# Decode attention on cached keys and values: scores and value products as column-tiled, zero-padded matmuls

A Trainium2 kernel in raw Bass, reviewed for correctness before it was run.

## The reference

~~~python
import jax, jax.numpy as jnp
from jax import lax
import numpy as np
D_MODEL = 1024
BATCH = 1
SEQ = 1024
DEPTH = 1
DEC_BATCH = 8
DEC_SEQ = 1
PAST_LEN = 2048
PAGE_SIZE = 128
N_HEADS = 16
HEAD_DIM = 64
N_KV_HEADS = 4
GROUP = N_HEADS // N_KV_HEADS
ATTN_WIDTH = N_HEADS * HEAD_DIM
KV_WIDTH = N_KV_HEADS * HEAD_DIM
WINDOW = 128
ATTN_BLOCK = WINDOW
ATTN_SCALE = HEAD_DIM ** -0.5
NEG_BIG = -1e30
SGU_CHUNK = 128
SGU_WIDTH = D_MODEL
SGU_GROUPS = 8
SGU_GROUP_DIM = SGU_WIDTH // SGU_GROUPS
D_FF = 4 * D_MODEL
EPS = 1e-6
IN_SIZES = (SGU_WIDTH, SGU_WIDTH, ATTN_WIDTH, KV_WIDTH, KV_WIDTH, D_MODEL, D_MODEL)
IN_WIDTH = sum(IN_SIZES)
IN_OFFSETS = tuple(int(o) for o in np.cumsum(IN_SIZES)[:-1])
kernel_name = "hybrid_gated_sgu_swa_decoder_step"
def rmsnorm(x, g):
    xf = x.astype(jnp.float32)
    y = xf * lax.rsqrt(jnp.mean(xf * xf, axis=-1, keepdims=True) + EPS)
    return (y * g.astype(jnp.float32)).astype(x.dtype)
def alibi_slopes():
    h = jnp.arange(1, N_HEADS + 1, dtype=jnp.float32)
    return jnp.exp2(-8.0 * h / N_HEADS)
def in_proj(x, ln1_g, w_in):
    xn = rmsnorm(x, ln1_g)
    h = xn @ w_in
    u, v, q, k, va, ga, gb = jnp.split(h, IN_OFFSETS, axis=-1)
    u = jax.nn.gelu(u)
    v = jax.nn.gelu(v)
    lead = x.shape[:-1]
    q = q.reshape(lead + (N_KV_HEADS, GROUP, HEAD_DIM))
    k = k.reshape(lead + (N_KV_HEADS, HEAD_DIM))
    va = va.reshape(lead + (N_KV_HEADS, HEAD_DIM))
    return u, v, q, k, va, ga, gb
def sink_attend(q, k, v, dist, valid, sinks, slopes):
    s = jnp.einsum('...qhgd,...shd->...hgqs', q, k).astype(jnp.float32) * ATTN_SCALE
    s = s - slopes.reshape(N_KV_HEADS, GROUP, 1, 1) * dist.astype(jnp.float32)
    s = jnp.where(valid, s, NEG_BIG)
    sink = jnp.broadcast_to(sinks.astype(jnp.float32).reshape(N_KV_HEADS, GROUP, 1, 1), s.shape[:-1] + (1,))
    p = jax.nn.softmax(jnp.concatenate([s, sink], axis=-1), axis=-1)[..., :-1]
    return jnp.einsum('...hgqs,...shd->...qhgd', p.astype(v.dtype), v)
def swa_prompt(q, k, v, sinks, slopes):
    B, T = q.shape[0], q.shape[1]
    nb = T // ATTN_BLOCK
    qb = q.reshape(B, nb, ATTN_BLOCK, N_KV_HEADS, GROUP, HEAD_DIM)
    kb = k.reshape(B, nb, ATTN_BLOCK, N_KV_HEADS, HEAD_DIM)
    vb = v.reshape(B, nb, ATTN_BLOCK, N_KV_HEADS, HEAD_DIM)
    prev = lambda a: jnp.concatenate([jnp.zeros_like(a[:, :1]), a[:, :-1]], axis=1)
    kband = jnp.concatenate([prev(kb), kb], axis=2)
    vband = jnp.concatenate([prev(vb), vb], axis=2)
    qi = jnp.arange(ATTN_BLOCK)[:, None] + ATTN_BLOCK
    kj = jnp.arange(2 * ATTN_BLOCK)[None, :]
    diff = qi - kj
    blk = jnp.arange(nb)[:, None, None]
    key_ok = (blk * ATTN_BLOCK + kj[None] - ATTN_BLOCK) >= 0
    valid = (((diff >= 0) & (diff <= WINDOW))[None] & key_ok)[:, None, None]
    o = sink_attend(qb, kband, vband, diff, valid, sinks, slopes)
    w = min(WINDOW, T)
    return o.reshape(B, T, ATTN_WIDTH), k[:, T - w:], v[:, T - w:]
def swa_sample(q, k, v, cache_k, cache_v, sinks, slopes):
    T = q.shape[1]
    w_buf = cache_k.shape[1]
    kf = jnp.concatenate([cache_k, k], axis=1)
    vf = jnp.concatenate([cache_v, v], axis=1)
    diff = (jnp.arange(T)[:, None] + w_buf) - jnp.arange(w_buf + T)[None, :]
    valid = (diff >= 0) & (diff <= WINDOW)
    o = sink_attend(q, kf, vf, diff, valid, sinks, slopes)
    return o.reshape(q.shape[0], T, ATTN_WIDTH), kf[:, T:], vf[:, T:]
def causal_mix_matrix(sgu_w):
    mask = jnp.tril(jnp.ones((SGU_CHUNK, SGU_CHUNK), dtype=bool))
    return sgu_w * mask.astype(sgu_w.dtype)
def sgu_prompt(u, v, g, sgu_w, sgu_b):
    B, T, _ = v.shape
    nc = T // SGU_CHUNK
    vn = rmsnorm(v, g).reshape(B, nc, SGU_CHUNK, SGU_GROUPS, SGU_GROUP_DIM)
    mixed = jnp.einsum('gts,bcsgd->bctgd', causal_mix_matrix(sgu_w), vn) + sgu_b.T[None, None, :, :, None]
    return u * mixed.reshape(B, T, SGU_WIDTH)
def sgu_sample(u, v, g, sgu_w, sgu_b):
    Bd, T, _ = v.shape
    vn = rmsnorm(v, g)
    vg = vn.reshape(Bd, T, SGU_GROUPS, SGU_GROUP_DIM)
    w = causal_mix_matrix(sgu_w)[:, :T, :T]
    mixed = jnp.einsum('gts,bsgd->btgd', w, vg) + sgu_b[:, :T].T[None, :, :, None]
    return u * mixed.reshape(Bd, T, SGU_WIDTH), vn
def merge_and_ffn(x, a, b, ga, gb, w_oa, w_ob, w_out, ln2_g, w_up, w_down):
    h = jax.nn.sigmoid(ga) * (a @ w_oa) + jax.nn.sigmoid(gb) * (b @ w_ob)
    x = x + h @ w_out
    xn = rmsnorm(x, ln2_g)
    return x + jnp.square(jax.nn.relu(xn @ w_up)) @ w_down
def setup_inputs(seed: int = 0) -> dict:
    key = jax.random.key(seed)
    ks = jax.random.split(key, 20)
    nrm = lambda k, shape, scale: jax.random.normal(k, shape, jnp.float32) * scale
    gain = lambda k, shape: 1.0 + nrm(k, shape, 0.02)
    cache_shape = (DEPTH, DEC_BATCH, WINDOW, N_KV_HEADS, HEAD_DIM)
    return {
        "x_prompt": nrm(ks[0], (BATCH, SEQ, D_MODEL), 1.0),
        "x_sample": nrm(ks[1], (DEC_BATCH, DEC_SEQ, D_MODEL), 1.0),
        "cache_k_win": nrm(ks[2], cache_shape, 1.0),
        "cache_v_win": nrm(ks[3], cache_shape, 1.0),
        "ln1_g": gain(ks[4], (DEPTH, D_MODEL)),
        "w_in": nrm(ks[5], (DEPTH, D_MODEL, IN_WIDTH), D_MODEL ** -0.5),
        "sgu_norm_g": gain(ks[6], (DEPTH, SGU_WIDTH)),
        "sgu_w": nrm(ks[7], (DEPTH, SGU_GROUPS, SGU_CHUNK, SGU_CHUNK), 0.5 * SGU_CHUNK ** -0.5),
        "sgu_b": 1.0 + nrm(ks[8], (DEPTH, SGU_GROUPS, SGU_CHUNK), 0.1),
        "attn_sinks": nrm(ks[9], (DEPTH, N_HEADS), 1.0),
        "w_oa": nrm(ks[10], (DEPTH, SGU_WIDTH, D_MODEL), SGU_WIDTH ** -0.5),
        "w_ob": nrm(ks[11], (DEPTH, ATTN_WIDTH, D_MODEL), ATTN_WIDTH ** -0.5),
        "w_out": nrm(ks[12], (DEPTH, D_MODEL, D_MODEL), D_MODEL ** -0.5),
        "ln2_g": gain(ks[13], (DEPTH, D_MODEL)),
        "w_up": nrm(ks[14], (DEPTH, D_MODEL, D_FF), D_MODEL ** -0.5),
        "w_down": nrm(ks[15], (DEPTH, D_FF, D_MODEL), D_FF ** -0.5),
        "lnf_g": gain(ks[16], (D_MODEL,)),
    }
def reference(x_prompt, x_sample, cache_k_win, cache_v_win, ln1_g, w_in, sgu_norm_g, sgu_w, sgu_b,
              attn_sinks, w_oa, w_ob, w_out, ln2_g, w_up, w_down, lnf_g):
    slopes = alibi_slopes().astype(jnp.float32)
    xp, xs = x_prompt, x_sample
    kp_l, vp_l, ks_l, vs_l, sv_l = [], [], [], [], []
    for l in range(DEPTH):
        u, v, q, k, va, ga, gb = in_proj(xp, ln1_g[l], w_in[l])
        a = sgu_prompt(u, v, sgu_norm_g[l], sgu_w[l], sgu_b[l])
        b, kw, vw = swa_prompt(q, k, va, attn_sinks[l], slopes)
        xp = merge_and_ffn(xp, a, b, ga, gb, w_oa[l], w_ob[l], w_out[l], ln2_g[l], w_up[l], w_down[l])
        kp_l.append(kw)
        vp_l.append(vw)
        u, v, q, k, va, ga, gb = in_proj(xs, ln1_g[l], w_in[l])
        a, vrows = sgu_sample(u, v, sgu_norm_g[l], sgu_w[l], sgu_b[l])
        b, kw, vw = swa_sample(q, k, va, cache_k_win[l], cache_v_win[l], attn_sinks[l], slopes)
        xs = merge_and_ffn(xs, a, b, ga, gb, w_oa[l], w_ob[l], w_out[l], ln2_g[l], w_up[l], w_down[l])
        ks_l.append(kw)
        vs_l.append(vw)
        sv_l.append(vrows)
    y_prompt = rmsnorm(xp, lnf_g)
    y_sample = rmsnorm(xs, lnf_g)
    new_k_win_prompt = jnp.stack(kp_l)
    new_v_win_prompt = jnp.stack(vp_l)
    new_k_win_sample = jnp.stack(ks_l)
    new_v_win_sample = jnp.stack(vs_l)
    new_sgu_v_sample = jnp.stack(sv_l)
    return (y_prompt, y_sample, new_k_win_prompt, new_v_win_prompt, new_k_win_sample, new_v_win_sample, new_sgu_v_sample)
_drawn_inputs = setup_inputs
def setup_inputs(seed=0):
    import zlib
    import numpy as np
    out = dict(_drawn_inputs(seed))
    spreads = {}
    factors = {'ln1_g': 2.717, 'sgu_norm_g': 19.523, 'ln2_g': 3.099, 'lnf_g': 23.461, 'attn_sinks': 5.943}
    for name, (base, spread) in spreads.items():
        noise = np.random.default_rng([zlib.crc32(name.encode()), seed]).standard_normal(out[name].shape)
        drawn = base * np.exp(spread * noise) if base else spread * noise
        out[name] = __import__('jax').numpy.asarray(drawn.astype(out[name].dtype))
    for name, factor in factors.items():
        out[name] = (out[name] * factor).astype(out[name].dtype)
    return out
~~~

## The kernel before

This version passed the check below.

Parts that the change does not touch are left out, as marked.

~~~python
from contextlib import ExitStack
import concourse.bass as bass
from concourse import mybir
from concourse.alu_op_type import AluOpType as ALU
F32 = mybir.dt.float32
F32R = mybir.dt.float32r
ACT = mybir.ActivationFunctionType
ds = bass.ds
class Chain:
    def __init__(self, eng, sem):
        self.eng, self.sem, self.n, self.local, self.outer = eng, sem, 0, 0, []
    def link(self, instruction):
        instruction.then_inc(self.sem, 1)
        self.local += 1
        self.eng.wait_ge(self.sem, self.n + self.local)
    def enter(self, i, per):
        self.outer.append((self.n + self.local, per))
        self.n, self.local = self.n + self.local + i * per, 0
    def leave(self, turns):
        before, per = self.outer.pop()
        assert self.local == per, self.local
        self.n, self.local = before + turns * per, 0
def build_trunk(nc, x_prompt, x_sample, cache_k, cache_v, ln1_g, w_in, sgu_norm_g, sgu_w, sgu_b,
                sinks, w_oa, w_ob, w_out, ln2_g, w_up, w_down, lnf_g,
                y_prompt, y_sample, k_win_p, v_win_p, k_win_s, v_win_s, sgu_v_s, x_keep, xn_keep, h_keep, rs_keep):
    P = 128
    SEQ, D = x_prompt.shape[1], x_prompt.shape[2]
    NB = x_sample.shape[0]
    T = SEQ + NB
    NT = 3
    TN = T // NT
    KT = D // P
    NBLK = SEQ // P
    NTOK = NBLK + 1
    W, NG, HD = cache_k.shape[2], cache_k.shape[3], cache_k.shape[4]
    H = sinks.shape[1]
    HPG = H // NG
    GS = sgu_w.shape[1]
    NC = w_up.shape[2] // D
    EPS = 1e-6
    SCALE = float(HD) ** -0.5
    ROWS = [P] * NBLK + [NB]
    assert T == NT * TN and TN <= 512 and W == P and HD == 64 and HPG == 4 and GS == KT and NB * H == P
    OU, OV, OQ = 0, D, 2 * D
    OK = OQ + H * HD
    OVA = OK + NG * HD
    OGA = OVA + NG * HD
    OGB = OGA + D
    w_in, w_oa, w_ob, w_out = w_in[0], w_oa[0], w_ob[0], w_out[0]
    w_up, w_down = w_up[0], w_down[0]
    JA = 0
    JB = JA + 3 * NG
    JW = JB + KT
    NS = (JB + 3) * NT
    NU = NG * NBLK
    assert NBLK == 8 and KT == 8 and NT == 3 and NG % 2 == 0
    with ExitStack() as ctx:
# ... lines 58 to 70 left out
        ACTB = KT * T * 4
# ... lines 72 to 91 left out
        o = 4 * (HPG + 2) * T + 8 * NBLK * HD
        assert o + 4 * T <= ACTB
        kv_t0 = place("kv_t0", [P, T], F32, r_2 + o)
        p_t = place("p_t", [P, 2, HPG, P], F32, r_3 + o)
        YS = 4
        gate_b = place("gate_b", [P, KT, T], F32, r_2)
        mix = place("mix", [P, KT, T], F32, r_2)
        res = place("res", [P, KT, T], F32, r_2)
        x_t = place("x_t", [P, KT, T], F32, r_3)
        y_t = place("y_t", [P, YS, D], F32, r_3)
        CB = NB * NG * HD * 4
        ck = place("ck", [P, NB, NG * HD], F32, r_3)
        cv = place("cv", [P, NB, NG * HD], F32, r_3 + CB)
        ck_t = place("ck_t", [P, 2, NG, P], F32, r_3 + 2 * CB)
        o = r_3 + 2 * CB + 8 * NG * P
        st_sb = place("st_sb", [P, P], F32, o)
        prod_t = place("prod_t", [HD, NB, H], F32, o + 512)
        dbias = place("dbias", [P, W + 1], F32, o + 1024)
        dprob = place("dprob", [P, W + 2], F32, o + 1024 + 544)
        q_two = place("q_two", [P, NB, NG // 2, 2 * HPG], F32, o + 2112)
        dp_t = place("dp_t", [P, NB, H], F32, o + 2624)
        dself = place("dself", [P, P], F32, o + 3136)
        d_o = place("d_o", [HD, NB, H], F32, o + 3648)
        assert o + 4160 <= r_3 + 8 * KT // 2 * T // 2 + 4 * (KT // 2 * P) * 4 + 4 * P
        r_raw, r_whi, r_wlo = (region(2 * KT * P * 4) for _ in range(3))
        raw = place("raw", [P, 2, KT, P], F32, r_raw)
        w_hi = place("w_hi", [P, 2, KT, P], F32R, r_whi)
        w_lo = place("w_lo", [P, 2, KT, P], F32R, r_wlo)
        kv_raw = place("kv_raw", [P, KT, P], F32, r_whi)
        HT = T // 2
        HN = HT // 2
        MH = KT // 2
        MW = MH * P
        wbuf = [place(f"wbuf{n}", [P, MH, MW], F32, at_) for n, at_ in enumerate(
            (r_3 + 8 * MH * HT + 4 * MH * MW + 4 * NB * HPG, r_3 + 8 * MH * HT, r_0b, r_0b + 4 * MH * MW, r_raw))]
        t_0 = place("t_0", [P, MH, HT], F32, r_0b + 8 * MH * MW)
        t_1 = place("t_1", [P, MH, HT], F32, r_0b + 8 * MH * MW + 4 * MH * HT)
# ... lines 129 to 146 left out
        gw = place("gw", [P, KT], F32, r_dec)
        wt00 = place("wt00", [P, GS], F32, r_dec + 4 * NB * H)
        r_s = region(4 * T + 8 * MH * HT)
        dist8 = place("dist8", [P, 2 * P], F32, r_s)
        abias = place("abias", [P, HPG, 2 * P], F32, r_s + 1024)
        SW = 2 * P + 1
        prob = place("prob", [P, 2, HPG, SW], F32, r_s + 1024 + 8 * HPG * P)
        o = r_s + 1024 + 8 * HPG * P + 8 * HPG * SW
        kv_t = [kv_t0, place("kv_t1", [P, T], F32, o)]
        kv_tail = place("kv_tail", [P, 2, 2 * HD], F32, o + 4 * T)
        assert o + 4 * T + 16 * HD <= at[0]
        wt = place("wt", [P, GS, P], F32, r_s)
        sgu_raw = place("sgu_raw", [P, GS, P], F32, r_s + 4 * T)
        rstd_b = place("rstd_b", [P, T], F32, r_s)
        xp_hi = [place(f"xp_hi{n}", [P, MH, HT], F32R, at_) for n, at_ in enumerate((r_3, r_s + 4 * T))]
        xp_lo = [place(f"xp_lo{n}", [P, MH, HT], F32R, at_ + 4 * MH * HT) for n, at_ in enumerate((r_3, r_s + 4 * T))]
        tmp = place("tmp", [P, D], F32, o)
        XS, XB = 5, 4 * KT * P
        assert 4 * D + 3 * XB <= 4 * HPG * T and 2 * XB <= 8 * HPG * SW
        xg = [place(f"xg{n}", [P, KT, P], F32, at_) for n, at_ in enumerate(
            [r_2 + 4 * D + XB * n for n in range(3)] + [r_s + 1024 + 8 * HPG * P + XB * n for n in range(2)])]
        ps = ctx.enter_context(nc.psum_tensor("ps", [P, 8, 512], F32))
        def pset(s, rows=slice(0, P)):
            return ps[rows, 3 * s:3 * s + 3, 0:TN]
        KA = KT // 2
        def kv_part(n):
            return ps[:, (7, 1, 5)[n], 0:3 * P if n < 2 else 2 * P + NB]
# ... lines 174 to 182 left out
        def sem(name):
            return ctx.enter_context(nc.semaphore(name))
# ... lines 185 to 194 left out
        xg_done, xn_ready, xhi_done, xn_done = sem("xg_done"), sem("xn_ready"), sem("xhi_done"), sem("xn_done")
        abias_ready = sem("abias_ready")
        kv_turned, v_moved, tail_ready, tail_out = sem("kv_turned"), sem("v_moved"), sem("tail_ready"), sem("tail_out")
        scores_ready, scores_masked = sem("scores_ready"), sem("scores_masked")
        exp_done, rden_done, probs_ready, probs_turned = sem("exp_done"), sem("rden_done"), sem("probs_ready"), sem("probs_turned")
        pt_a, pt_v = sem("pt_a"), sem("pt_v")
        pv_done = sem("pv_done")
        o_moved = sem("o_moved")
        ck_in, cv_in, dk_turned, dk_moved, dst_ready = sem("ck_in"), sem("cv_in"), sem("dk_turned"), sem("dk_moved"), sem("dst_ready")
        dst_done = sem("dst_done")
        dst_moved, dprod_ready, ds_ready, dmasked, dexp = sem("dst_moved"), sem("dprod_ready"), sem("ds_ready"), sem("dmasked"), sem("dexp")
        dprobs, dp_turned, dp_moved, dpv_done, do_ready, db_ready = (sem(n) for n in ("dprobs", "dp_turned", "dp_moved", "dpv_done", "do_ready", "db_ready"))
        dbias_ready, q_two_zero, q_two_ready = sem("dbias_ready"), sem("q_two_zero"), sem("q_two_ready")
        nsink_ready = sem("nsink_ready")
        sgu_in, sgu_masked, wt_turned, wt_ready = sem("sgu_in"), sem("sgu_masked"), sem("wt_turned"), sem("wt_ready")
        gain_in = sem("gain_in")
        gate_ready, vt_turned, v_rstd, vn_ready, mixed, mix_ready = (sem(n) for n in ("gate_ready", "vt_turned", "v_rstd", "vn_ready", "mixed", "mix_ready"))
        vs_stored = sem("vs_stored")
        vsq_ready, vsq_added, vss_ready, vvar_ready, vs_ready, vsq_all = (sem(n) for n in ("vsq_ready", "vsq_added", "vss_ready", "vvar_ready", "vs_ready", "vsq_all"))
        xn_kept = [sem(f"xn_kept{n}") for n in range(XS)]
        kv_in, kv_done = sem("kv_in"), sem("kv_done")
        xn_in = {(kh, th): sem(f"xn_in{kh}{th}") for kh in range(2) for th in range(2)}
# ... lines 217 to 235 left out
        NM = 6 + 2 * NC
        HALVES = 14 * NM
        G_OB, G_V, G_U, G_GA, G_OA, G_OUT, G_UP = range(7)
# ... lines 239 to 298 left out
        OUT_AT = ((0, 0), (0, 0), (0, 1), (1, 1), (1, 0), (1, 1), (0, 1))
        C_ORDER = ((0, 0), (1, 0), (1, 1), (0, 1))
        C_LAST = (1, 4, 5, 6)
# ... lines 302 to 309 left out
        FIN = {4: (0,), 5: (1,), 10: (2,), 11: (3,), 12: (4,), 13: (5, 6)}
        FIN_UP = {6: (0,), 7: (1,), 10: (2,), 11: (3,), 12: (4,), 13: (5, 6)}
# ... lines 312 to 320 left out
        def _(sp):
# ... lines 322 to 327 left out
            sp.dma_start(x_stage[0:NB, NBLK, :], x_sample[:, 0, :]).then_inc(x_in[NBLK], 16)
            def load(j, s, two):
                sp.wait_ge(w_split, j + 1)
                for dst, src in two:
# ... lines 332 to 389 left out
            for g in range(NM):
                for w in range(14):
# ... lines 392 to 439 left out
                    if g == G_V and w == 10:
                        sp.wait_ge(xp_split, 2 * (7 * G_V + 6))
                        sp.dma_start(gv_row[0:NB, :], sgu_norm_g.to_broadcast([NB, D])).then_inc(gain_in, 16)
                        sp.dma_start(bb[:, :, :].rearrange("p g t -> p (g t)"),
                                     sgu_b.rearrange("a g t -> a (g t)").to_broadcast([P, GS * P])).then_inc(gain_in, 16)
            sp.wait_ge(xp_split, 2 * 7 * (NM - 1))
            sp.dma_start(gf_row[:, :], lnf_g.rearrange("(a n) -> a n", a=1).to_broadcast([P, D])).then_inc(gf_in, 16)
# ... lines 447 to 453 left out
            sp.wait_ge(win_stored, 32)
            sp.wait_ge(tail_out, 64 * NG)
        @block.gpsimd
        def _(pool):
# ... lines 458 to 495 left out
            chain.link(nc.gpsimd.affine_select(out=dist8[:, :], in_=dist8[:, :], compare_op=ALU.is_ge,
                                               fill=-1e34, base=0, pattern=[[1, 2 * P]], channel_multiplier=-1))
            nc.gpsimd.memset(dstat[:, 0:1], 0.0).then_inc(const_ready, 1)
            def unit(u, slot, b):
                lo = P if b == 0 else 0
                pool.wait_ge(rden_done, u + 1)
                p = prob[:, slot, :, lo:2 * P]
                nc.gpsimd.tensor_tensor(p, p, rden[:, slot, :].unsqueeze(2).to_broadcast([P, HPG, 2 * P - lo]),
                                        ALU.mult).then_inc(probs_ready, 1)
            pool.wait_ge(nsink_ready, 1)
            def bias(g):
                nc.gpsimd.tensor_copy(nsink_g[:, :], nsink[:, g * HPG:(g + 1) * HPG])
                nc.gpsimd.tensor_tensor(
                    abias[:, :, :], dist8[:, :].unsqueeze(1).to_broadcast([P, HPG, 2 * P]),
                    slopes[:, g * HPG:(g + 1) * HPG].unsqueeze(2).to_broadcast([P, HPG, 2 * P]),
                    ALU.mult).then_inc(abias_ready, 1)
            bias(0)
            for u in range(NU):
                if u % NBLK == NBLK - 1 and u + 1 < NU:
                    pool.wait_ge(scores_masked, HPG * (u + 1))
                    bias(u // NBLK + 1)
                unit(u, u % 2, u % NBLK)
            pool.wait_ge(pv_done, NU)
            nc.gpsimd.memset(q_two[:, :, :, :], 0.0).then_inc(q_two_zero, 1)
            nc.gpsimd.iota(dbias[:, :], pattern=[[8, W + 1]], base=-8 * W, channel_multiplier=0,
                           allow_small_or_imprecise_dtypes=True).then_inc(dbias_ready, 1)
            pool.wait_ge(sgu_in, 16)
            nc.gpsimd.affine_select(out=sgu_raw[:, :, :], in_=sgu_raw[:, :, :], compare_op=ALU.is_ge, fill=0.0,
                                    base=0, pattern=[[0, GS], [-1, P]], channel_multiplier=1).then_inc(sgu_masked, 1)
            def buffer(g, name):
                return wbuf[roles(g)[name]][:, :, :]
            def add_s3(g):
                pool.wait_ge(*wb_loads(g, "21"))
# ... lines 529 to 542 left out
            def add_square(m):
# ... lines 544 to 546 left out
                acc = sq_acc[:, :, 0:HT]
                nc.gpsimd.tensor_tensor(acc, acc, square_at(m), ALU.add).then_inc(sq_added, 1)
            def add_h(m):
                pool.wait_ge(h_kept[m // 2], 2 * 16)
# ... lines 551 to 565 left out
            def add_square_v(n, into, m):
# ... lines 567 to 569 left out
                acc = c_half(sq_v, into)
                nc.gpsimd.tensor_tensor(acc, acc, c_half(sq_v, m), ALU.add).then_inc(vsq_added, 1)
            def rsqrt_v(n, t0, t1):
                pool.wait_ge(vvar_ready, n)
                nc.gpsimd.tensor_tensor(rstd[:, t0:t1], var[:, t0:t1], mhalf[:, t0:t1], ALU.pow).then_inc(v_rstd, 1)
            add_s1(G_V)
            add_square_v(0, 0, 1)
# ... lines 577 to 579 left out
            pool.wait_ge(vsq_added, 3)
            nc.gpsimd.tensor_tensor(sq_v[:, 0, 0:HT], sq_v[:, 0, 0:HT], sq_v[:, 1, 0:HT], ALU.add).then_inc(vsq_added, 1)
            add_square_v(4, 4, 5)
            rsqrt_v(1, 0, 4)
# ... lines 584 to 591 left out
            for g in range(G_U, NM):
# ... lines 593 to 605 left out
                if g == G_OUT:
                    for m in (1, 2, 3):
                        add_square(m)
                    pool.wait_ge(sq_added, 3)
                    nc.gpsimd.tensor_tensor(sq_acc[:, 0, 0:HT], sq_acc[:, 0, 0:HT], sq_acc[:, 1, 0:HT], ALU.add).then_inc(sq_added, 1)
                    add_s3(G_UP)
                    add_s2(G_UP)
                    pool.wait_ge(var_ready, 1)
                    nc.gpsimd.tensor_tensor(rstd[:, :], var[:, :], mhalf[:, :], ALU.pow).then_inc(rs_ready, 1)
            for t in range(NTOK):
                r = ROWS[t]
# ... lines 617 to 621 left out
        def _(act):
            def copy(dst, src):
                return nc.scalar.activation(dst, src, ACT.Copy)
            def copy_scaled(dst, src, scale):
# ... lines 626 to 630 left out
            def w_high(j):
# ... lines 632 to 634 left out
                elif j > 2:
                    act.wait_ge(job_done, j)
                copy(w_hi[:, j % 2], raw[:, j % 2]).then_inc(w_hi_ready, 1)
            def high(t):
                r = ROWS[t]
                act.wait_ge(xn_ready, t + 1)
                copy(xn_hi[:, :, toks(t)], xg[t % XS][:, :, 0:r]).then_inc(xhi_done, 1)
            for t in range(NTOK):
                r = ROWS[t]
# ... lines 644 to 648 left out
                act.wait_ge(xt_done, t + 1)
                copy(x_t[:, 0:KA, toks(t)], turned(t)[:, 0:KA, 0:r]).then_inc(xt_moved, 1)
                if t >= 2:
                    high(t - 2)
# ... lines 653 to 658 left out
            def bank_high(n):
# ... lines 660 to 667 left out
                if j >= JB:
                    copy(gate_b[:, j - JB, cols], ps[:, b, 0:TN]).then_inc(bank_hi if n < NS else gate_free, 1)
                    return
                par, pair = j // 3 % 2, j % 3 - 1
# ... lines 672 to 687 left out
            def move_pt(u):
                act.wait_ge(probs_turned, u + 1)
                if u >= 1:
                    act.wait_ge(pv_done, u)
                copy(p_t[:, 1, :, :], ps[:, 4 + 2 * (u % 2), :].rearrange("p (h q) -> p h q", h=HPG)).then_inc(pt_a, 1)
            def out(u):
                g, b = u // NBLK, u % NBLK
# ... lines 695 to 707 left out
            for u in range(NU):
# ... lines 709 to 719 left out
                if b == 3:
                    act.wait_ge(tail_ready, g * 2 + 2)
                    for kv, (wp, ws) in enumerate(((k_win_p, k_win_s), (v_win_p, v_win_s))):
                        act.dma_start(ws[0, :, W - 1].rearrange("b g d -> b (g d)")[:, g * HD:(g + 1) * HD],
                                      kv_tail[0:NB, 1, kv * HD:(kv + 1) * HD]).then_inc(tail_out, 16)
# ... lines 725 to 729 left out
            act.wait_ge(pv_done, NU)
            act.dma_start(ck[:, :, :], cache_k[0].rearrange("b w g d -> w b (g d)")).then_inc(ck_in, 16)
            act.dma_start(cv[:, :, :], cache_v[0].rearrange("b w g d -> w b (g d)")).then_inc(cv_in, 16)
            act.dma_start(sgu_raw[:, :, :], sgu_w[0].rearrange("g t s -> t g s")).then_inc(sgu_in, 16)
            w_high(JB + 4)
            bank_high(NS)
            bank_high(NS + 1)
            for n in range(NB // 2):
                act.wait_ge(dk_turned, n + 1)
                if n >= 2:
                    act.wait_ge(dst_done, n - 1)
                copy(ck_t[:, n % 2, :, :], ps[:, 6 + n % 2, :].rearrange("p (g w) -> p g w", g=NG)).then_inc(dk_moved, 1)
                bank_high(NS + 2 + n)
                if n == 0:
                    w_high(JB + 5)
            w_high(JB + 6)
            bank_high(NS + 6)
            act.wait_ge(dmasked, 1)
            nc.scalar.activation(dprob[:, :], dprob[:, :], ACT.Exp, scale=-1.0, bias=dstat[:, 0:1],
                                 accum_out=dstat[:, 1:2]).then_inc(dexp, 1)
            bank_high(NS + 7)
            bank_high(NS + 8)
# ... lines 752 to 754 left out
            def w_high_piece(h):
# ... lines 756 to 761 left out
                else:
                    act.wait_ge({3: s3_in, 5: s1_in, 6: s4_in}[i], 16 * (g + 1))
                copy(wp_hi[:, h % 2], w_source(g, i, q)).then_inc(wp_hi_ready, 1)
            def x_high(n, half):
                g, i = n // 7, n % 7
                if n == 1:
                    act.wait_ge(tail_out, 64 * NG)
                elif n > 1:
                    act.wait_ge(prod_done, 4 * (n - 1))
# ... lines 771 to 782 left out
                else:
                    again = 9 if g not in in_place else 1
                    pairs = g == G_OUT and i == 2
                    act.wait_ge(t_added, t_count(g, 2 + 2 * half if pairs else {2: 3, 3: 5, 4: 7, 5: again}[i] + half))
                copy(xp_hi[n % 2][:, 2 * half:2 * half + 2, :], x_source(g, i, half)).then_inc(xp_hi_ready, 1)
            def out_act(h):
                g, i = h // 14, h // 2 % 7
# ... lines 790 to 846 left out
            with nc.allow_non_contiguous_dma(reason="one number of each group"):
                act.dma_start(wt00[:, :], sgu_w[0, :, 0, 0:1].rearrange("g s -> s g").to_broadcast([P, GS])).then_inc(gain_in, 16)
            x_high(0, 0)
            x_high(0, 1)
# ... lines 851 to 893 left out
        def _(dve):
            chain = Chain(dve, chain_v)
            tt, ts, cp = nc.vector.tensor_tensor, nc.vector.tensor_scalar, nc.vector.tensor_copy
            def split_lo(j, s):
                dve.wait_ge(w_hi_ready, j + 1)
                tt(w_lo[:, s], raw[:, s], w_hi[:, s].bitcast(F32), ALU.subtract).then_inc(w_split, 1)
            def copy_xt(t):
                dve.wait_ge(xt_done, t + 1)
                cp(x_t[:, KA:KT, toks(t)], turned(t)[:, KA:KT, 0:ROWS[t]]).then_inc(xt_moved_v, 1)
            def scale_x(t):
                dve.wait_ge(xg_done, t + 1)
                dve.wait_ge(rstd_spread, t + 1)
                x_ = xg[t % XS][:, :, 0:ROWS[t]]
                tt(x_, x_, ps[:, 6, 0:ROWS[t]].unsqueeze(1).to_broadcast([P, KT, ROWS[t]]), ALU.mult).then_inc(xn_ready, 1)
            def low(t):
                dve.wait_ge(xhi_done, t + 1)
                tt(xn_lo[:, :, toks(t)], xg[t % XS][:, :, 0:ROWS[t]], xn_hi[:, :, toks(t)].bitcast(F32), ALU.subtract).then_inc(xn_done, 1)
            for t in range(NTOK):
                copy_xt(t)
# ... lines 913 to 961 left out
            def recip(u):
                dve.wait_ge(exp_done, u + 1)
                nc.vector.reciprocal(rden[:, u % 2, :], den[:, u % 2, :]).then_inc(rden_done, 1)
            def move_pt(u):
                dve.wait_ge(probs_turned, u + 1)
# ... lines 967 to 970 left out
                else:
                    cp(p_t[:, 0, :, :], ps[:, 3 + 2 * (u % 2), :].rearrange("p (h q) -> p h q", h=HPG)).then_inc(pt_v, 1)
            def move_v(g, n):
                dve.wait_ge(kv_turned, 3 * g + n + 1)
                if n == 1:
                    if g >= 1:
                        dve.wait_ge(tail_out, 64 * g)
                    cp(kv_tail[:, 0, :], ps[:, 7, 3 * P:4 * P]).then_inc(tail_ready, 1)
                cp(v_dup[g % 2][:, 4 * n:4 * n + 4, :],
                   ps[:, 7, :].rearrange("p (t c) -> p t c", t=4)[:, :, HD:P]).then_inc(v_moved, 1)
# ... lines 981 to 992 left out
            for u in range(NU):
# ... lines 994 to 997 left out
                if b == 2:
                    dve.wait_ge(kv_turned, 3 * g + 3)
                    cp(kv_tail[0:NB, 1, :], ps[0:NB, 7, 0:P]).then_inc(tail_ready, 1)
                if u + 1 < NU:
                    mask(u + 1)
# ... lines 1003 to 1006 left out
                if u + 1 < NU:
                    recip(u + 1)
                if b in (0, 2, 5):
                    w = j + {0: 1, 2: 2, 5: 3}[b]
                    split_lo(w, w % 2)
            for n in banks_at(NU - 1):
                bank_low(n)
            split_lo(JB + 4, 0)
            dve.wait_ge(pv_done, NU)
            dve.wait_ge(q_two_zero, 1)
            for odd in range(2):
                last = cp(q_two[odd * HD:(odd + 1) * HD, :, :, odd * HPG:(odd + 1) * HPG],
                          q_dec[:, :, :].rearrange("p b (a e h) -> p b a e h", a=NG // 2, e=2)[:, :, :, odd, :])
            last.then_inc(q_two_ready, 1)
            for col, row in ((slopes, slope_row), (nsink, nsink_row)):
                chain.link(tt(dself[:, :].rearrange("p (b h) -> p b h", b=NB), ident[:, :].rearrange("p (b h) -> p b h", b=NB),
                              col[:, :].unsqueeze(1).to_broadcast([P, NB, H]), ALU.mult))
                chain.link(nc.vector.reduce_sum(row[:, :], dself[:, :], axis=mybir.AxisListType.X))
            dve.wait_ge(dbias_ready, 1)
            ts(dbias[:, :], dbias[:, :], slope_row[:, 0:1], None, ALU.mult)
            cp(dprob[:, W + 1:W + 2], nsink_row[:, :])
            tt(prod_t[:, :, :].rearrange("p b (g h) -> p b g h", g=NG), q_dec[:, :, :].rearrange("p b (g h) -> p b g h", g=NG),
               k_dec[:, :, :].rearrange("p g b -> p b g").unsqueeze(3).to_broadcast([HD, NB, NG, HPG]),
               ALU.mult).then_inc(dprod_ready, 1)
            split_lo(JB + 5, 1)
            dve.wait_ge(dst_done, NB // 2)
            cp(st_sb[:, :], ps[:, 5, 0:P]).then_inc(dst_moved, 1)
            split_lo(JB + 6, 0)
            dve.wait_ge(ds_ready, 1)
            nc.vector.tensor_tensor_reduce(out=dprob[:, 0:W + 1], in0=ps[:, 4, 0:W + 1], in1=dbias[:, :],
                                           scale=-SCALE, scalar=nsink_row[:, 0:1], op0=ALU.add, op1=ALU.min,
                                           accum_out=dstat[:, 0:1]).then_inc(dmasked, 1)
            dve.wait_ge(dexp, 1)
            chain.link(nc.vector.reciprocal(dstat[:, 2:3], dstat[:, 1:2]))
            chain.link(ts(dprob[:, 0:W + 1], dprob[:, 0:W + 1], dstat[:, 2:3], None, ALU.mult))
            ts(dself[:, :], ident[:, :], dprob[:, W:W + 1], None, ALU.mult).then_inc(dprobs, 1)
            split_lo(JB + 7, 1)
            dve.wait_ge(dp_turned, 1)
            cp(dp_t[:, :, :].rearrange("p b h -> p (b h)"), ps[:, 3, 0:P]).then_inc(dp_moved, 1)
            dve.wait_ge(dpv_done, 1)
            vb = v_dec[:, :, :].rearrange("p g b -> p b g").unsqueeze(3).to_broadcast([HD, NB, NG, HPG])
            chain.link(tt(d_o[:, :, :].rearrange("p b (g h) -> p b g h", g=NG),
                          ps[0:HD, 7, 0:P].rearrange("p (b g h) -> p b g h", b=NB, g=NG), vb, ALU.mult))
            pairs = d_o[:, :, :].rearrange("p b (a e h) -> p (b a) e h", e=2, h=HPG)
            for odd in range(2):
                last = tt(pairs[:, :, odd], ps[odd * HD:(odd + 1) * HD, 6, 0:P].rearrange("p (c e h) -> p c e h", e=2, h=HPG)[:, :, odd],
                          pairs[:, :, odd], ALU.add)
            chain.link(last)
            for par in range(2):
                last = cp(b_all[par * HD:(par + 1) * HD, :, SEQ:T], d_o[:, :, :].rearrange("p b (t r) -> p r t b", r=2)[:, par])
            last.then_inc(db_ready, 1)
            def variances(bank):
                ts(var[:, 0:NBLK], ps[:, bank, 0:NBLK], 1.0 / D, EPS, ALU.mult, ALU.add)
                return ts(var[0:NB, NBLK:], ps[0:NB, bank, NBLK:NTOK], 1.0 / D, EPS, ALU.mult, ALU.add)
            def w_low_piece(h):
                g, i, q = h // 14, h // 2 % 7, h % 2
                dve.wait_ge(wp_hi_ready, h + 1)
                tt(wp_lo[:, h % 2], w_source(g, i, q), wp_hi[:, h % 2].bitcast(F32), ALU.subtract).then_inc(wp_split, 1)
            def x_low(n, half):
                two = slice(2 * half, 2 * half + 2)
                dve.wait_ge(xp_hi_ready, 2 * n + half + 1)
                tt(xp_lo[n % 2][:, two, :], x_source(n // 7, n % 7, half), xp_hi[n % 2][:, two, :].bitcast(F32),
                   ALU.subtract).then_inc(xp_split, 1)
            def out_dve(h):
# ... lines 1071 to 1073 left out
                for p in (2 * (h % 2), 2 * (h % 2) + 1):
# ... lines 1075 to 1080 left out
                    minus = i in (3, 4, 5) if g in adds_up else i == 5
                    tt(slot, slot, banks(p), ALU.subtract if minus else ALU.add).then_inc(out_v, 1)
            def add_square(m):
                dve.wait_ge(sq_ready, m + 1)
                if m > 5:
                    dve.wait_ge(sq_summed, m - 5)
                acc = sq_acc[:, :, HT:T]
                tt(acc, acc, square_at(m), ALU.add).then_inc(sq_summed, 1)
            def finish_up(g, m):
                dve.wait_ge(*c_moved(g, m))
# ... lines 1091 to 1096 left out
            def finish_a(m):
                dve.wait_ge(*act_done(G_U, m))
                a_ = c_half(mix, m)
                tt(a_, a_, c_half(gate, m), ALU.mult).then_inc(fin_v, 1)
            def finish_ob(m):
                mh, n = C_ORDER[m // 2][0], m % 2
                dve.wait_ge(*c_moved(G_OB, m))
                dve.wait_ge(gate_ready, MH * mh + 2 * n + 2)
                c = c_half(gate, m)
                tt(c, c, c_half(gate_b, m), ALU.mult).then_inc(fin_v, 1)
            def finish_oa(m):
                dve.wait_ge(*c_moved(G_OA, m))
                dve.wait_ge(*act_done(G_GA, m))
                c = c_half(h_t, m)
                tt(c, c, c_half(gate, m), ALU.mult).then_inc(fin_v, 1)
            def add_kept(m):
                dve.wait_ge(hk_in[m - 6], 16)
                dve.wait_ge(*dve_done(G_OA, m))
                c = c_half(h_t, m)
                tt(c, c, c_half(gate, m - 6), ALU.add).then_inc(h_summed, 1)
            def blocks(g, n):
                return [[quarter(x_of[g], kh, th, n) for th in range(2)] for kh in range(2)]
            def x_sum1(g, n):
# ... lines 1120 to 1130 left out
                elif g == G_UP or g in down:
                    dve.wait_ge(*act_done(g - 1, 6 + n))
                tt(x_source(g, 5, n), b[0][0], b[0][1], ALU.subtract).then_inc(t_added, 1)
            def x_sum2(g, n):
                b = blocks(g, n)
# ... lines 1136 to 1144 left out
            def x_sum3(g, n):
                b = blocks(g, n)
                tt(x_source(g, 3, n), b[1][1], b[0][1], ALU.subtract).then_inc(t_added, 1)
            def x_sum4(g, n):
                b = blocks(g, n)
# ... lines 1150 to 1179 left out
            dve.wait_ge(wt_turned, 1)
            cp(wt[:, :, :], ps[:, 6:8, :].rearrange("p a (g q) -> p (a g) q", q=P)).then_inc(wt_ready, 1)
            w_low_piece(0)
            def variances_v(n):
# ... lines 1184 to 1190 left out
            def total_v():
                dve.wait_ge(vsq_ready, 8)
                dve.wait_ge(vsq_added, 6)
                chain.link(tt(c_half(sq_v, 6), c_half(sq_v, 6), c_half(sq_v, 7), ALU.add))
                tt(sq_v[:, 0, HT:T], sq_v[:, 0, HT:T], sq_v[:, 1, HT:T], ALU.add).then_inc(vsq_all, 1)
            def move_mixed(t):
                r, bank = ROWS[t], 4 + 2 * (t % 2)
                dve.wait_ge(mixed, t + 1)
                if t == NBLK:
# ... lines 1200 to 1202 left out
                    chain.link(tt(m, m, gw[:, :].unsqueeze(2).to_broadcast([P, KT, r]), ALU.mult))
                    tt(m, m, bb[:, :, 0:1].to_broadcast([P, KT, r]), ALU.add).then_inc(mix_ready, 1)
                    return
                for k in range(KT):
# ... lines 1207 to 1210 left out
            for h in range(HALVES):
# ... lines 1212 to 1214 left out
                if (g, w) == (G_UP, 2):
                    add_square(7)
                    dve.wait_ge(sq_summed, 3)
                    tt(sq_acc[:, 0, HT:T], sq_acc[:, 0, HT:T], sq_acc[:, 1, HT:T], ALU.add).then_inc(sq_summed, 1)
                if (g, w) == (G_V, 13):
                    variances_v(0)
# ... lines 1221 to 1269 left out
        def _(pe):
            mm = nc.tensor.matmul
            def turn(out, in_, r=P):
                return nc.tensor.transpose(out, in_, ident[0:r, 0:r])
            def bank(j, n, s, b, ready=None, ks=range(KT)):
# ... lines 1275 to 1368 left out
            for u in range(NU):
# ... lines 1370 to 1388 left out
                for n in banks_at(u):
                    filler(n)
            values(NU - 1, (NG - 1) % 2, NBLK - 1)
            def gate_bank(m, ks=range(KT)):
                if m < NT:
                    pe.wait_ge(bank_free, NS + m + 1)
                else:
                    pe.wait_ge(gate_free, m - NT + 1)
                n = NS + m
                bank(n // NT, None, n // NT % 2, n % NT, ks=ks)
            gate_bank(0)
            gate_bank(1)
            pe.wait_ge(ck_in, 16)
            pe.wait_ge(o_moved, NU + 1)
            for n in range(NB // 2 + 1):
                if n < NB // 2:
                    if n >= 2:
                        pe.wait_ge(dk_moved, n - 1)
                    for m in range(4):
                        last = turn(ps[:, 6 + n % 2, m * P:(m + 1) * P], ck[:, 2 * n + m // 2, m % 2 * P:(m % 2 + 1) * P])
                    last.then_inc(dk_turned, 1)
                if n == 1:
                    pe.wait_ge(q_two_ready, 1)
                if n >= 1:
                    pe.wait_ge(dk_moved, n)
                    for m in range(4):
                        b = 2 * (n - 1) + m // 2
                        c = b * H + m % 2 * 2 * HPG
                        last = mm(ps[:, 5, c:c + 2 * HPG], ck_t[:, (n - 1) % 2, m, :], q_two[:, b, m % 2, :], start=True, stop=True)
                    last.then_inc(dst_done, 1)
                if n < NB // 2:
                    gate_bank(2 + n)
            gate_bank(6)
            pe.wait_ge(dst_moved, 1)
            pe.wait_ge(dprod_ready, 1)
            turn(ps[:, 4, 0:P], st_sb[:, :])
            mm(ps[:, 4, P:P + 1], prod_t[:, :, :].rearrange("p b h -> p (b h)"), ones[0:HD, 0:1],
               start=True, stop=True).then_inc(ds_ready, 1)
            gate_bank(7)
            gate_bank(8)
            pe.wait_ge(dprobs, 1)
            turn(ps[:, 3, 0:P], dprob[:, 0:W])
            mm(ps[0:HD, 7, 0:P], ones[:, 0:HD], dself[:, :], start=True, stop=True).then_inc(dp_turned, 1)
            gate_bank(9)
            pe.wait_ge(dp_moved, 1)
            pe.wait_ge(cv_in, 16)
            def cache_values(samples):
                for b in samples:
                    for two in range(NG // 2):
                        c = b * H + two * 2 * HPG
                        last = mm(ps[:, 6, c:c + 2 * HPG], cv[:, b, two * P:(two + 1) * P], dp_t[:, b, two * 2 * HPG:(two + 1) * 2 * HPG],
                                  start=True, stop=True)
                return last
            for m in range(10, 15):
                for half in range(2):
                    if m < 12:
                        last = cache_values(range(4 * (m - 10) + 2 * half, 4 * (m - 10) + 2 * half + 2))
                        if m == 11 and half == 1:
                            last.then_inc(dpv_done, 1)
                    gate_bank(m, range(half * KT // 2, (half + 1) * KT // 2))
                if m == 12:
                    pe.wait_ge(sgu_masked, 1)
                    pe.wait_ge(db_ready, 1)
                    for g in range(GS):
                        last = turn(ps[:, 6 + g // 4, (g % 4) * P:(g % 4 + 1) * P], sgu_raw[:, g, :])
                    last.then_inc(wt_turned, 1)
            pe.wait_ge(gate_free, 15)
            def sums(bank):
                pe.wait_ge(sq_added, 4)
                pe.wait_ge(sq_summed, 4)
                for t in range(NTOK):
                    last = mm(ps[0:ROWS[t], bank, t:t + 1], sq_acc[:, 0, toks(t)], ones[:, 0:1], start=True, stop=True)
                return last
            def turn_v(t):
# ... lines 1463 to 1550 left out
_INS = ["x_prompt", "x_sample", "cache_k_win", "cache_v_win", "ln1_g", "w_in", "sgu_norm_g", "sgu_w", "sgu_b",
        "attn_sinks", "w_oa", "w_ob", "w_out", "ln2_g", "w_up", "w_down", "lnf_g"]
def kernel(**inputs):
# ... lines 1554 to 1558 left out
    for name in _INS:
        a = np.ascontiguousarray(inputs[name])
        arrays["in_" + name] = a
        ins.append(nc.dram_tensor("in_" + name, a.shape, mybir.dt.from_np(a.dtype), kind="ExternalInput").ap())
# ... lines 1563 to 1567 left out
    outs = [nc.dram_tensor("out_" + name, shape, F32, kind="ExternalOutput").ap() for name, shape in shapes]
    x_keep = nc.dram_tensor("x_keep", (xp[2], xp[1] + xs[0]), F32, kind="Internal").ap()
    kept = [nc.dram_tensor(name, (xp[2], xp[1] + xs[0]), F32, kind="Internal").ap() for name in ("xn_keep", "h_keep")]
    rs_keep = nc.dram_tensor("rs_keep", (1, xp[1] + xs[0]), F32, kind="Internal").ap()
# ... lines 1572 to 1575 left out
~~~

## The change

The decode branch of the attention stops using narrow matmuls that stream eight query or probability columns past full cache tiles. Queries and probabilities go into zero-padded 32-column stationary blocks (`q_pad`, `dp_pad`), and each pair of samples gets its own 32-partition strip of one PSUM bank, accumulated over four matmuls. Scores therefore arrive with (sample, head) on the partitions and need no transpose; the value products get one transpose afterwards. The pads and a second half of `ck_t` reuse space that the prompt attention has finished with, so all transposed keys can be held at once.

~~~diff
--- before.py
+++ after.py
@@ -101,16 +101,13 @@
         y_t = place("y_t", [P, YS, D], F32, r_3)
         CB = NB * NG * HD * 4
         ck = place("ck", [P, NB, NG * HD], F32, r_3)
         cv = place("cv", [P, NB, NG * HD], F32, r_3 + CB)
-        ck_t = place("ck_t", [P, 2, NG, P], F32, r_3 + 2 * CB)
         o = r_3 + 2 * CB + 8 * NG * P
         st_sb = place("st_sb", [P, P], F32, o)
         prod_t = place("prod_t", [HD, NB, H], F32, o + 512)
         dbias = place("dbias", [P, W + 1], F32, o + 1024)
         dprob = place("dprob", [P, W + 2], F32, o + 1024 + 544)
-        q_two = place("q_two", [P, NB, NG // 2, 2 * HPG], F32, o + 2112)
-        dp_t = place("dp_t", [P, NB, H], F32, o + 2624)
         dself = place("dself", [P, P], F32, o + 3136)
         d_o = place("d_o", [HD, NB, H], F32, o + 3648)
         assert o + 4160 <= r_3 + 8 * KT // 2 * T // 2 + 4 * (KT // 2 * P) * 4 + 4 * P
         r_raw, r_whi, r_wlo = (region(2 * KT * P * 4) for _ in range(3))
@@ -160,8 +157,15 @@
         rstd_b = place("rstd_b", [P, T], F32, r_s)
         xp_hi = [place(f"xp_hi{n}", [P, MH, HT], F32R, at_) for n, at_ in enumerate((r_3, r_s + 4 * T))]
         xp_lo = [place(f"xp_lo{n}", [P, MH, HT], F32R, at_ + 4 * MH * HT) for n, at_ in enumerate((r_3, r_s + 4 * T))]
         tmp = place("tmp", [P, D], F32, o)
+        BP = NB // 4 * (NG // 2)
+        QW = 2 * HPG
+        assert BP * QW == 4 * QW == 32
+        q_pad = place("q_pad", [P, 4, BP * (32 + QW)], F32, r_s + 4 * T + 4 * GS * P)
+        dp_pad = place("dp_pad", [P, 4, BP * (32 + QW)], F32, r_s + 4 * T + 4 * GS * P + 16 * BP * (32 + QW))
+        assert r_s + 4 * T + 4 * GS * P + 32 * BP * (32 + QW) <= o
+        ck_t = [place(f"ck_t{n}", [P, 2, NG, P], F32, at_) for n, at_ in enumerate((r_3 + 2 * CB, o))]
         XS, XB = 5, 4 * KT * P
         assert 4 * D + 3 * XB <= 4 * HPG * T and 2 * XB <= 8 * HPG * SW
         xg = [place(f"xg{n}", [P, KT, P], F32, at_) for n, at_ in enumerate(
             [r_2 + 4 * D + XB * n for n in range(3)] + [r_s + 1024 + 8 * HPG * P + XB * n for n in range(2)])]
@@ -200,12 +204,12 @@
         pt_a, pt_v = sem("pt_a"), sem("pt_v")
         pv_done = sem("pv_done")
         o_moved = sem("o_moved")
         ck_in, cv_in, dk_turned, dk_moved, dst_ready = sem("ck_in"), sem("cv_in"), sem("dk_turned"), sem("dk_moved"), sem("dst_ready")
-        dst_done = sem("dst_done")
-        dst_moved, dprod_ready, ds_ready, dmasked, dexp = sem("dst_moved"), sem("dprod_ready"), sem("ds_ready"), sem("dmasked"), sem("dexp")
+        dcv_done, dcv_moved = sem("dcv_done"), sem("dcv_moved")
+        dprod_ready, ds_ready, dmasked, dexp = sem("dprod_ready"), sem("ds_ready"), sem("dmasked"), sem("dexp")
         dprobs, dp_turned, dp_moved, dpv_done, do_ready, db_ready = (sem(n) for n in ("dprobs", "dp_turned", "dp_moved", "dpv_done", "do_ready", "db_ready"))
-        dbias_ready, q_two_zero, q_two_ready = sem("dbias_ready"), sem("q_two_zero"), sem("q_two_ready")
+        dbias_ready, pads_zero, q_pad_ready = sem("dbias_ready"), sem("pads_zero"), sem("q_pad_ready")
         nsink_ready = sem("nsink_ready")
         sgu_in, sgu_masked, wt_turned, wt_ready = sem("sgu_in"), sem("sgu_masked"), sem("wt_turned"), sem("wt_ready")
         gain_in = sem("gain_in")
         gate_ready, vt_turned, v_rstd, vn_ready, mixed, mix_ready = (sem(n) for n in ("gate_ready", "vt_turned", "v_rstd", "vn_ready", "mixed", "mix_ready"))
@@ -515,9 +519,10 @@
                     pool.wait_ge(scores_masked, HPG * (u + 1))
                     bias(u // NBLK + 1)
                 unit(u, u % 2, u % NBLK)
             pool.wait_ge(pv_done, NU)
-            nc.gpsimd.memset(q_two[:, :, :, :], 0.0).then_inc(q_two_zero, 1)
+            nc.gpsimd.memset(q_pad[:, :, :], 0.0).then_inc(pads_zero, 1)
+            nc.gpsimd.memset(dp_pad[:, :, :], 0.0).then_inc(pads_zero, 1)
             nc.gpsimd.iota(dbias[:, :], pattern=[[8, W + 1]], base=-8 * W, channel_multiplier=0,
                            allow_small_or_imprecise_dtypes=True).then_inc(dbias_ready, 1)
             pool.wait_ge(sgu_in, 16)
             nc.gpsimd.affine_select(out=sgu_raw[:, :, :], in_=sgu_raw[:, :, :], compare_op=ALU.is_ge, fill=0.0,
@@ -735,11 +740,9 @@
             bank_high(NS)
             bank_high(NS + 1)
             for n in range(NB // 2):
                 act.wait_ge(dk_turned, n + 1)
-                if n >= 2:
-                    act.wait_ge(dst_done, n - 1)
-                copy(ck_t[:, n % 2, :, :], ps[:, 6 + n % 2, :].rearrange("p (g w) -> p g w", g=NG)).then_inc(dk_moved, 1)
+                copy(ck_t[n // 2][:, n % 2, :, :], ps[:, 6 + n % 2, :].rearrange("p (g w) -> p g w", g=NG)).then_inc(dk_moved, 1)
                 bank_high(NS + 2 + n)
                 if n == 0:
                     w_high(JB + 5)
             w_high(JB + 6)
@@ -1012,13 +1015,13 @@
             for n in banks_at(NU - 1):
                 bank_low(n)
             split_lo(JB + 4, 0)
             dve.wait_ge(pv_done, NU)
-            dve.wait_ge(q_two_zero, 1)
+            dve.wait_ge(pads_zero, 2)
             for odd in range(2):
-                last = cp(q_two[odd * HD:(odd + 1) * HD, :, :, odd * HPG:(odd + 1) * HPG],
-                          q_dec[:, :, :].rearrange("p b (a e h) -> p b a e h", a=NG // 2, e=2)[:, :, :, odd, :])
-            last.then_inc(q_two_ready, 1)
+                last = cp(q_pad[odd * HD:(odd + 1) * HD, :, :].rearrange("p c (n x) -> p c n x", n=BP)[:, :, :, odd * HPG:(odd + 1) * HPG],
+                          q_dec[:, :, :].rearrange("p (c b) (a e h) -> p c (b a) e h", c=4, a=NG // 2, e=2)[:, :, :, odd, :])
+            last.then_inc(q_pad_ready, 1)
             for col, row in ((slopes, slope_row), (nsink, nsink_row)):
                 chain.link(tt(dself[:, :].rearrange("p (b h) -> p b h", b=NB), ident[:, :].rearrange("p (b h) -> p b h", b=NB),
                               col[:, :].unsqueeze(1).to_broadcast([P, NB, H]), ALU.mult))
                 chain.link(nc.vector.reduce_sum(row[:, :], dself[:, :], axis=mybir.AxisListType.X))
@@ -1028,29 +1031,30 @@
             tt(prod_t[:, :, :].rearrange("p b (g h) -> p b g h", g=NG), q_dec[:, :, :].rearrange("p b (g h) -> p b g h", g=NG),
                k_dec[:, :, :].rearrange("p g b -> p b g").unsqueeze(3).to_broadcast([HD, NB, NG, HPG]),
                ALU.mult).then_inc(dprod_ready, 1)
             split_lo(JB + 5, 1)
-            dve.wait_ge(dst_done, NB // 2)
-            cp(st_sb[:, :], ps[:, 5, 0:P]).then_inc(dst_moved, 1)
             split_lo(JB + 6, 0)
             dve.wait_ge(ds_ready, 1)
-            nc.vector.tensor_tensor_reduce(out=dprob[:, 0:W + 1], in0=ps[:, 4, 0:W + 1], in1=dbias[:, :],
+            nc.vector.tensor_tensor_reduce(out=dprob[:, 0:W + 1], in0=ps[:, 5, 0:W + 1], in1=dbias[:, :],
                                            scale=-SCALE, scalar=nsink_row[:, 0:1], op0=ALU.add, op1=ALU.min,
                                            accum_out=dstat[:, 0:1]).then_inc(dmasked, 1)
             dve.wait_ge(dexp, 1)
             chain.link(nc.vector.reciprocal(dstat[:, 2:3], dstat[:, 1:2]))
             chain.link(ts(dprob[:, 0:W + 1], dprob[:, 0:W + 1], dstat[:, 2:3], None, ALU.mult))
             ts(dself[:, :], ident[:, :], dprob[:, W:W + 1], None, ALU.mult).then_inc(dprobs, 1)
             split_lo(JB + 7, 1)
             dve.wait_ge(dp_turned, 1)
-            cp(dp_t[:, :, :].rearrange("p b h -> p (b h)"), ps[:, 3, 0:P]).then_inc(dp_moved, 1)
+            cp(dp_pad[:, :, :].rearrange("p c (n x) -> p c n x", n=BP)[:, :, :, 0:QW],
+               ps[:, 3, 0:P].rearrange("p (c n x) -> p c n x", c=4, n=BP)).then_inc(dp_moved, 1)
+            dve.wait_ge(dcv_done, 1)
+            cp(st_sb[:, :], ps[:, 6, 0:P]).then_inc(dcv_moved, 1)
             dve.wait_ge(dpv_done, 1)
             vb = v_dec[:, :, :].rearrange("p g b -> p b g").unsqueeze(3).to_broadcast([HD, NB, NG, HPG])
             chain.link(tt(d_o[:, :, :].rearrange("p b (g h) -> p b g h", g=NG),
                           ps[0:HD, 7, 0:P].rearrange("p (b g h) -> p b g h", b=NB, g=NG), vb, ALU.mult))
             pairs = d_o[:, :, :].rearrange("p b (a e h) -> p (b a) e h", e=2, h=HPG)
             for odd in range(2):
-                last = tt(pairs[:, :, odd], ps[odd * HD:(odd + 1) * HD, 6, 0:P].rearrange("p (c e h) -> p c e h", e=2, h=HPG)[:, :, odd],
+                last = tt(pairs[:, :, odd], ps[odd * HD:(odd + 1) * HD, 4, 0:P].rearrange("p (c e h) -> p c e h", e=2, h=HPG)[:, :, odd],
                           pairs[:, :, odd], ALU.add)
             chain.link(last)
             for par in range(2):
                 last = cp(b_all[par * HD:(par + 1) * HD, :, SEQ:T], d_o[:, :, :].rearrange("p b (t r) -> p r t b", r=2)[:, par])
@@ -1399,54 +1403,43 @@
             gate_bank(0)
             gate_bank(1)
             pe.wait_ge(ck_in, 16)
             pe.wait_ge(o_moved, NU + 1)
-            for n in range(NB // 2 + 1):
-                if n < NB // 2:
-                    if n >= 2:
-                        pe.wait_ge(dk_moved, n - 1)
-                    for m in range(4):
-                        last = turn(ps[:, 6 + n % 2, m * P:(m + 1) * P], ck[:, 2 * n + m // 2, m % 2 * P:(m % 2 + 1) * P])
-                    last.then_inc(dk_turned, 1)
-                if n == 1:
-                    pe.wait_ge(q_two_ready, 1)
-                if n >= 1:
-                    pe.wait_ge(dk_moved, n)
-                    for m in range(4):
-                        b = 2 * (n - 1) + m // 2
-                        c = b * H + m % 2 * 2 * HPG
-                        last = mm(ps[:, 5, c:c + 2 * HPG], ck_t[:, (n - 1) % 2, m, :], q_two[:, b, m % 2, :], start=True, stop=True)
-                    last.then_inc(dst_done, 1)
-                if n < NB // 2:
-                    gate_bank(2 + n)
+            for n in range(4):
+                if n >= 2:
+                    pe.wait_ge(dk_moved, n - 1)
+                for m in range(BP):
+                    last = turn(ps[:, 6 + n % 2, m * P:(m + 1) * P], ck[:, 2 * n + m // 2, m % 2 * P:(m % 2 + 1) * P])
+                last.then_inc(dk_turned, 1)
+                gate_bank(2 + n)
             gate_bank(6)
-            pe.wait_ge(dst_moved, 1)
             pe.wait_ge(dprod_ready, 1)
-            turn(ps[:, 4, 0:P], st_sb[:, :])
-            mm(ps[:, 4, P:P + 1], prod_t[:, :, :].rearrange("p b h -> p (b h)"), ones[0:HD, 0:1],
-               start=True, stop=True).then_inc(ds_ready, 1)
+            mm(ps[:, 5, P:P + 1], prod_t[:, :, :].rearrange("p b h -> p (b h)"), ones[0:HD, 0:1], start=True, stop=True)
+            pe.wait_ge(q_pad_ready, 1)
+            pe.wait_ge(dk_moved, 4)
+            for m in range(BP):
+                for c in range(4):
+                    last = mm(ps[32 * c:32 * c + 32, 5, 0:P], q_pad[:, c, 32 * m:32 * m + 32], ck_t[c // 2][:, c % 2, m, :],
+                              start=(m == 0), stop=(m == BP - 1))
+            last.then_inc(ds_ready, 1)
             gate_bank(7)
             gate_bank(8)
             pe.wait_ge(dprobs, 1)
             turn(ps[:, 3, 0:P], dprob[:, 0:W])
             mm(ps[0:HD, 7, 0:P], ones[:, 0:HD], dself[:, :], start=True, stop=True).then_inc(dp_turned, 1)
             gate_bank(9)
             pe.wait_ge(dp_moved, 1)
             pe.wait_ge(cv_in, 16)
-            def cache_values(samples):
-                for b in samples:
-                    for two in range(NG // 2):
-                        c = b * H + two * 2 * HPG
-                        last = mm(ps[:, 6, c:c + 2 * HPG], cv[:, b, two * P:(two + 1) * P], dp_t[:, b, two * 2 * HPG:(two + 1) * 2 * HPG],
-                                  start=True, stop=True)
-                return last
+            for m in range(BP):
+                for c in range(4):
+                    last = mm(ps[32 * c:32 * c + 32, 6, 0:P], dp_pad[:, c, 32 * m:32 * m + 32],
+                              cv[:, 2 * c + m // 2, m % 2 * P:(m % 2 + 1) * P], start=(m == 0), stop=(m == BP - 1))
+            last.then_inc(dcv_done, 1)
             for m in range(10, 15):
-                for half in range(2):
-                    if m < 12:
-                        last = cache_values(range(4 * (m - 10) + 2 * half, 4 * (m - 10) + 2 * half + 2))
-                        if m == 11 and half == 1:
-                            last.then_inc(dpv_done, 1)
-                    gate_bank(m, range(half * KT // 2, (half + 1) * KT // 2))
+                gate_bank(m)
+                if m == 10:
+                    pe.wait_ge(dcv_moved, 1)
+                    turn(ps[:, 4, 0:P], st_sb[:, :]).then_inc(dpv_done, 1)
                 if m == 12:
                     pe.wait_ge(sgu_masked, 1)
                     pe.wait_ge(db_ready, 1)
                     for g in range(GS):
~~~

## The check

The check is the build for the chip, then a run in the instruction-level simulator with its race detector on. The run must end, and the outputs must be finite and agree with the reference within bounds. The ways it can end:

A. it passes
B. a data race: two accesses to the same memory (SBUF, PSUM or DRAM) that nothing orders, a PSUM bank conflict among them
C. a semaphore race: a wait that different increments can meet, or an increment or clear that is not ordered with a wait and can change what the wait sees
D. deadlock or hang: instructions wait on each other for ever, whether the build finds the cycle, the simulator stops, or the run times out
E. NaN or inf turns up in an output or on the way
F. wrong values: finite, but they differ from the reference by more than the check allows
G. a read of memory that was never written or still holds another tile's data, or an access out of bounds
H. the build refuses the kernel: no space, an operand or instruction that the hardware rules do not allow, or a check of the builder such as low-precision accumulation
I. the chip stops the program with an error

## The review, before the run

**Padding.** `BP` = 4 and `QW` = 8, so a row holds 4·40 = 160 floats and block n sits at 40n. The window `32 * m:32 * m + 32` sees block m at columns 8m..8m+8 and no other block: offsets 0, 40, 80 and 120 against windows 0, 32, 64 and 96. Output row 32c + 8m + 4e + h equals 16·sample + head, which matches `dbias`, `nsink_row` and the self-score column. `ck_t[c // 2][:, c % 2, m, :]` and `cv[:, 2 * c + m // 2, ...]` use the same (c, m). The pads are zeroed over their whole width, so unused columns add 0 × finite.

**Value side.** Bank 6 holds (sample, head) rows by (e, d) columns. After `turn(ps[:, 4, 0:P], st_sb[:, :])`, partition e·64+d and column 16·sample+head are what `pairs[:, :, odd]` expects.

**Space.** Relative to `r_s`:
- `sgu_raw` ends at 8224, `q_pad` at 10784 and `dp_pad` at 13344, exactly `o`, so the assertion holds with equality.
- `ck_t1` spans 13344..17440, and `kv_tail` starts at 17472.

**Reuse before.** The pads lie over `prob`. Pool waits `pv_done` NU, which follows the last transposes of `prob`. `ck_t1` lies over `kv_t1`. ACT writes it after `dk_turned` 3, behind all PE units. PE's `gate_bank(3)` needs the job JB+4 split, which DVE makes after its unit loop, so an earlier DVE read of `kv_t1` should also be ordered.

**Reuse after.** `xp_hi[1]` and `xp_lo[1]` cover the pads and `ck_t1`. They already covered `sgu_raw`, which PE reads later (m = 12) than any pad. Whatever protects `sgu_raw` protects these. `st_sb` is now read until `dpv_done`, but `d_o` beside it lives longer, until `db_ready`.

**Semaphores.**
- `pads_zero`: two Pool increments, wait 2.
- `dk_moved`: four increments; waits 1, 2, 4. The dropped `dst_done` wait is unnecessary because each of the four `ck_t` halves is written once.
- `dcv_done`, `dcv_moved`, `dpv_done`, `q_pad_ready`: one increment and one wait each.

**Deadlock.**
- `gate_bank(6)` needs `gate_free` 4, which ACT gives at n = 1.
- `split_lo(JB + 6, 0)` precedes the `ds_ready` wait with nothing between. It needs only `w_high(JB + 6)`, hence gate bank 5, which PE finishes before `ds_ready`.
- `dp_moved` waits behind `split_lo(JB + 7, 1)`, which needs gate bank 8, already issued.
- `gate_bank(10)` sits between `dcv_done` and the `dcv_moved` wait and needs `gate_free` 8 (ACT after the exp). No cycle appears.

**PSUM.** Bank 6 is reused after `dk_moved` 4. Banks 4, 6 and 7 have been read before PE's `db_ready` wait and the `sgu_raw` transposes. Bank 5 was last read by `move_pt`. The gate banks are 0 to 2.

**Accumulation.** Four groups are open together in bank 5, and again in bank 6. The Trainium skill, "PSUM — Partial Sum Buffer", gives a start matmul a zero region of one bank times the quadrants written, so strips 0, 32, 64 and 96 do not clear one another. The self-score at column P is issued first. Later starts clear its bits but not its data, and nothing accumulates there again. The old bank 4 depended on the same rule.

**Least trusted.** The output at `ps[32 * c:32 * c + 32, ...]` with c = 3 is an fp32 matmul in the column tile at 96, with no explicit tile position. The Trainium skill, "TensorE: Matmul & The Clock Gate", lists 96 as a legal start, so the build should take it. The second doubt is unseen readers of the reused `r_s` space.

**Numerics.** Only exact zeros are added to the former sums.

Chances: A 77, B 6, C 1, D 2, E 1, F 4, G 1, H 7, I 1.

Forecast: A

## The result

The version passed the check. It also gave the right result on a Trainium2 chip.

## Why

**Four strips in one bank.** The m loop is outermost, so four accumulation groups are open together in bank 5, and later in bank 6. Each c writes `ps[32 * c:32 * c + 32, ...]`, exactly one 32-partition quadrant, with `start=(m == 0)`. The zero region named in the review is one bank times the written quadrants, so each start clears only its own strip. With 16-row strips, two groups would have shared a quadrant. Each start would then have cleared the other group's bits as well, so the groups would not have been independent; a strip starting at row 16 is also not at one of the column-tile starts 0, 32, 64 and 96 (not run).

**The self-score in the same bank.** Column P of bank 5 is written first, across all four quadrants. The later starts clear its bits but not its data. No matmul touches that column again before `tensor_tensor_reduce` reads `ps[:, 5, 0:W + 1]`. Accumulating into column P after the starts would have needed those bits (not run).

**The pad arithmetic.** Blocks lie at 0, 40, 80 and 120, and the windows start at 0, 32, 64 and 96. Window m therefore sees block m at offset 8m and nothing else. The four accumulated products land on separate rows, and all other rows receive zeros. With a pitch of 32, every block would have landed on rows 0 to 7 of its strip and been summed with the others (not run).

**Zeros before data.** Pool raises `pads_zero` twice, and DVE runs `dve.wait_ge(pads_zero, 2)` before it writes `q_pad`. The later copy into `dp_pad` follows in DVE program order. With a wait for 1, the order between the `dp_pad` memset and that copy would have rested on `dve.wait_ge(dbias_ready, 1)`, since the `iota` that raises it follows both memsets on Pool (not run).

**Reused space, on entry.** Relative to `r_s`, the pads occupy 8224 to 13344, inside the old `prob`. `ck_t[1]` occupies 13344 to 17440, inside `kv_t1` and below `kv_tail` at 17472. Pool and ACT both wait `pv_done` at NU before they write there.

**Reused space, on exit.** `xp_hi[1]` spans 4128 to 12384, and `xp_lo[1]` runs on to 20640. PE raises `ds_ready` after its last read of `q_pad` and `ck_t`. DVE then raises `dmasked`, and ACT waits for that before the exponential, ahead of any `x_high`. DVE waits `dcv_done` before it can write `xp_lo[1]`. For ACT's write of `xp_hi[1]` over part of `dp_pad`, the ordering line is not printed. `sgu_raw`, which PE reads later still, needed the same protection in the earlier version.

**Banks 4 to 7.** PE waits `dk_moved` at 4 before the score matmuls. That also frees banks 6 and 7 for the value products and the spread of `dself`. `st_sb` is copied from bank 6 before `dcv_moved`, and only then does PE transpose into bank 4. PE waits `db_ready` before the `sgu_raw` transposes reuse 6 and 7.

**No cycle.** On DVE, `dprobs` is raised before the wait for `dp_turned`, and the copy raising `dp_moved` stands before the wait for `dcv_done`. On PE, the value products raising `dcv_done` stand before its wait for `dcv_moved`. Between those two, `gate_bank(10)` needs `gate_free` 8, which `bank_high(NS + 7)` raises on ACT after the exponential, with no dependence on `dcv_moved`.

The passing run and the chip result confirm the whole. No run isolates any one of these orderings. The bodies of `bank` and most of `bank_high` are left out, so their waits are inferred.

## On a chip

By the Trainium skill, "PSUM — Partial Sum Buffer", the written-bits persist from earlier kernels, and a wrong clear shows as wrong numbers without an error, so a simulator pass alone leaves open whether the strips stay independent on silicon. The right result reported from a Trainium2 chip answers that for the run made; nothing shown speaks to other runs or to timing.

## The review in hindsight

The forecast was right. Two steps decided it: "strips 0, 32, 64 and 96 do not clear one another", which settled the four open groups, and the listing of pad offsets against windows, which settled the values.

The reuse arguments are sound but less direct than the code allows. For `ck_t1` the review goes through `dk_turned` 3 and `gate_bank(3)`. The plain `act.wait_ge(pv_done, NU)` ahead of ACT's cache loads already places ACT's writes after every PE unit.

For reuse afterwards it says "Whatever protects `sgu_raw` protects these." That leans on unseen lines for all three buffers. Against the writes of `xp_hi[1]` and `xp_lo[1]`, printed code closes `q_pad` (the chain `ds_ready`, `dmasked`, then ACT's exponential), `ck_t1` (DVE's own wait for `ds_ready`) and the end of `dp_pad` (DVE's wait for `dcv_done`), and leaves the rest of `dp_pad` to the inference.

The column tile at 96, named as least trusted, was accepted by the build.

## What to carry to other kernels

When small matmuls are packed into row strips of one PSUM bank, check that no two strips whose groups are open together, each with its own start, share a 32-partition quadrant, since a start clears bits over bank times quadrant; a result already stored in other columns of a quadrant that such a start touches keeps its data but must not be accumulated into afterwards. When zero-padded operands are read through sliding windows, write out every block offset against every window. When scratch moves into space another phase used, compute the byte ranges and, for each engine that reads or writes the old or new contents, find what orders it on entry and on exit.
